# A change to a kernel

A Trainium2 kernel in raw Bass. Each change is traced through the code before it is run; then its result is given, and at the end why.

## The inputs

From the reference program:

~~~python
D_MODEL = 1024
BATCH = 1
SEQ = 256
DEPTH = 1
DEC_BATCH = 8
DEC_SEQ = 8
PAST_LEN = 1024
PAGE_SIZE = 128
N_META = 16
RMS_EPS = 1e-6
D_INNER = 2 * D_MODEL
SSD_HEADDIM = 64
SSD_HEADS = D_INNER // SSD_HEADDIM
SSD_GROUPS = 8
D_STATE = 128
CONV_W = 4
CONV_DIM = D_INNER + 2 * SSD_GROUPS * D_STATE
SSD_CHUNK = 128
ATTN_HEADS = 16
ATTN_KV_HEADS = 4
HEAD_DIM = 64
ATTN_REP = ATTN_HEADS // ATTN_KV_HEADS
ATTN_DIM = ATTN_HEADS * HEAD_DIM
KV_DIM = ATTN_KV_HEADS * HEAD_DIM
ATTN_SCALE = HEAD_DIM ** -0.5
Q_BLOCK = 128
FORGET_BIAS = 8.0
IN_DIM = D_INNER + CONV_DIM + SSD_HEADS + ATTN_DIM + 2 * KV_DIM + ATTN_HEADS + 2 * D_MODEL
N_EXPERT_GROUPS = 4
EXPERTS_PER_GROUP = 8
N_EXPERTS = N_EXPERT_GROUPS * EXPERTS_PER_GROUP
TOP_K = 2
D_EXPERT = 512
MOE_BLOCK = 128
kernel_name = 'hybrid_ssd_fox_hmoe_decoder_step'
~~~

The reference program's inputs, by name, type and shape:

~~~text
x_prompt: float32 [1, 256, 1024]
x_sample: float32 [8, 8, 1024]
cache_k: float32 [1, 80, 128, 4, 64]
cache_v: float32 [1, 80, 128, 4, 64]
cache_logf: float32 [1, 80, 128, 16]
state_ssm: float32 [1, 8, 32, 64, 128]
state_conv: float32 [1, 8, 3, 4096]
page_table: int32 [8, 8]
meta_tokens: float32 [16, 1024]
norm1_g: float32 [1, 1024]
w_in: float32 [1, 1024, 9776]
conv_w: float32 [1, 4, 4096]
conv_b: float32 [1, 4096]
dt_bias: float32 [1, 32]
a_log: float32 [1, 32]
d_skip: float32 [1, 32]
ssd_norm_g: float32 [1, 2048]
b_forget: float32 [1, 16]
w_ssd_br: float32 [1, 2048, 1024]
w_attn_br: float32 [1, 1024, 1024]
w_out: float32 [1, 1024, 1024]
norm2_g: float32 [1, 1024]
w_router_group: float32 [1, 1024, 4]
b_router_group: float32 [1, 4]
w_router_expert: float32 [1, 1024, 32]
b_router_expert: float32 [1, 32]
w_exp_gate: float32 [1, 32, 1024, 512]
w_exp_up: float32 [1, 32, 1024, 512]
w_exp_down: float32 [1, 32, 512, 1024]
final_norm_g: float32 [1024]
~~~

## The kernel

This version passes the check below. Parts that the changes do not touch are left out, as marked.

~~~python
import math
import concourse.bass as bass
from concourse import mybir
from contextlib import ExitStack
F32 = mybir.dt.float32
I32 = mybir.dt.int32
U32 = mybir.dt.uint32
ALU = mybir.AluOpType
ACT = mybir.ActivationFunctionType
AX = mybir.AxisListType
P = 128
D = 1024
KT = D // P
# ... lines 14 to 19 left out
T = LP + NS
ROWS = [128, 128, 80]
COL = [0, 128, 256]
# ... lines 23 to 40 left out
EPS = 1e-6
NEG = -1e30
NE = 32
DE = 512
BLK = 32
NOVER = 20
NBLK = NE + NOVER
UNROLL = 6
FULL = 4
NSEQ_BLK = NE + 1
# ... lines 51 to 55 left out
def setup_phase(nc, A, S, sem):
    with ExitStack() as ctx:
# ... lines 58 to 65 left out
        xsq = tsb("xsq", [P, D])
        xn = tsb("xn", [P, 3, D])
# ... lines 68 to 76 left out
        ps = [ctx.enter_context(nc.psum_tensor(f"ps{i}", [P, 512], F32)) for i in range(8)]
        x_in, par_in, w_in_ready, kv_out = sem("x_in"), sem("par_in"), sem("small_w_in"), sem("kv_out")
        consts, xn_ok, tr_ps, tr_ev = sem("consts"), sem("xn_ok"), sem("tr_ps"), sem("tr_ev")
        par_ps, par_ev = sem("par_ps"), sem("par_ev")
        ssq, rstd_ok = S["row_squares_ok"], S["row_rstd_ok"]
        dt_ps, kv_ps, dtf_ev, ab_exp, sp_exp, sp_ln = (sem("dt_ps"), sem("kv_ps"), sem("dtf_ev"), sem("ab_exp"),
                                                       sem("sp_exp"), sem("sp_ln"))
        dt_ok, kv_ev, cum_ps, cum_ev, kt_ps = (sem("dt_ok"), sem("kv_ev"), sem("cum_ps"), sem("cum_ev"),
                                               sem("kt_ps"))
# ... lines 86 to 88 left out
        def _(sp):
            xp = A["x_prompt"].rearrange("a s d -> (a s) d")
            sp.dma_start(S["xtok"][0:16, 0, :], A["meta_tokens"]).then_inc(x_in, 16)
            sp.dma_start(S["xtok"][16:128, 0, :], xp[0:112, :]).then_inc(x_in, 16)
            sp.dma_start(S["xtok"][:, 1, :], xp[112:240, :]).then_inc(x_in, 16)
            sp.dma_start(S["xtok"][0:64, 2, :], A["x_sample"].rearrange("a s d -> (a s) d")).then_inc(x_in, 16)
            sp.dma_start(S["xtok"][64:80, 2, :], xp[240:256, :]).then_inc(x_in, 16)
# ... lines 96 to 113 left out
        def _(pool):
# ... lines 115 to 156 left out
            for t, r in enumerate(ROWS):
                pool.wait_ge(ssq, t + 1)
                pool.tensor_scalar(ss[0:r, t:t + 1], ss[0:r, t:t + 1], 1.0 / D, EPS, ALU.mult, ALU.add)
# ... lines 160 to 162 left out
        def _(act):
# ... lines 164 to 173 left out
            for t, r in enumerate(ROWS):
                act.activation(xsq[0:r, :], S["xtok"][0:r, t, :], ACT.Square,
                               accum_out=ss[0:r, t:t + 1]).then_inc(ssq, 1)
# ... lines 177 to 180 left out
            act.activation(sp_e[:, :, :], sp_z[:, :, :], ACT.Exp, scale=-1.0).then_inc(sp_exp, 1)
# ... lines 182 to 192 left out
        def _(v):
            v.wait_ge(consts, 1)
            v.memset(small[:, :, :], 0.0).then_inc(consts, 1)
            for t, r in enumerate(ROWS):
                v.wait_ge(rstd_ok, t + 1)
                v.tensor_scalar(xn[0:r, t, :], S["xtok"][0:r, t, :], ss[0:r, t:t + 1], None,
# ... lines 199 to 208 left out
            for t, r in enumerate(ROWS):
                for h in range(2):
                    v.wait_ge(tr_ps, 2 * t + h + 1)
                    v.tensor_tensor(S["xnT"][:, 4 * h:4 * h + 4, COL[t]:COL[t] + r],
# ... lines 213 to 267 left out
        def _(pe):
# ... lines 269 to 288 left out
            for t, r in enumerate(ROWS):
                for k in range(KT):
                    mm = pe.matmul(ps[4 + t][0:r, :], S["xnT"][:, k, COL[t]:COL[t] + r], w_kvf[:, k, 0:512],
                                   start=(k == 0), stop=(k == KT - 1))
                mm.then_inc(kv_ps, 1)
                for w, c0, c1 in ((w_dt, 0, 32), (w_kvf, 512, 528)):
                    o = 64 * t + (0 if w is w_dt else 32)
                    for k in range(KT):
                        mm = pe.matmul(ps[0][0:r, o:o + c1 - c0], S["xnT"][:, k, COL[t]:COL[t] + r],
# ... lines 298 to 330 left out
            for p in range(2):
                for t, r in enumerate(ROWS):
                    mm = pe.transpose(ps[5 + p][:, COL[t]:COL[t] + r], S["k"][0:r, t, P * p:P * p + P],
                                      S["ident"][0:r, 0:r])
            mm.then_inc(kt_ps, 1)
def ssd_phase(nc, A, S, sem):
    with ExitStack() as ctx:
# ... lines 338 to 360 left out
        ps = [ctx.enter_context(nc.psum_tensor(f"psg{i}", [P, 512], F32)) for i in range(8)]
        wf_in, wz_in, h0_in = S["w_channels_in"], S["w_z_in"], sem("h0_in")
        z_ps, z_th, z_ev, f_ps, f_ev, f_pad, tap0, taps, f_th, silu, compact = (
            sem(n) for n in ("z_ps", "z_th", "z_ev", "f_ps", "f_ev", "f_pad", "tap0", "taps", "f_th", "silu",
                             "compact"))
        tok_ps, tok_ev, r4_ok, seg_ps, e4_ok, cb_ps, cbm_ok, m_ok, x_ok, b_ok = (
            sem(n) for n in ("tok_ps", "tok_ev", "r4_ok", "seg_ps", "e4_ok", "cb_ps", "cbm_ok", "m_ok", "x_ok",
                             "b_ok"))
        ht_ps, ht_ev, st_ps, hp_ok, y_ps, y_raw, y_sqd, y_rs, y_n, yt_ps, yt_ev = (
            sem(n) for n in ("ht_ps", "ht_ev", "st_ps", "hp_ok", "y_ps", "y_raw", "y_sqd", "y_rs", "y_n", "yt_ps",
                             "yt_ev"))
        hs_ps, hs_ev, hf_ps, hf_ev, states_sent, cv_ps, cv_ev, cv_sent = (
            sem(n) for n in ("hs_ps", "hs_ev", "hf_ps", "hf_ev", "states_sent", "cv_ps", "cv_ev", "cv_sent"))
        pool_passed = S["pool_passed"]
        zero_ok = sem("zero_ok")
# ... lines 376 to 420 left out
        def _(pool):
# ... lines 422 to 426 left out
            with pool.Fori(0, G) as g:
# ... lines 428 to 462 left out
                for t, r in enumerate(ROWS):
                    pool.wait_ge(y_sqd, 3 * g + t + 1)
                    pool.sem_inc(pool_passed)
                    pool.tensor_scalar(yss[0:r, t:t + 1], yss[0:r, t:t + 1], 1.0 / 256, EPS, ALU.mult, ALU.add)
# ... lines 467 to 470 left out
        def _(act):
            act.wait_ge(zero_ok, 1)
            def channels_out(g):
                for m in range(4):
# ... lines 475 to 482 left out
                    act.activation(xc[:, m, :], xp[:, m, 0:360], ACT.Identity,
                                   bias=S["conv_bh"][:, bass.ds(o, 1)],
                                   scale=S["conv_wh"][:, 0, bass.ds(o, 1)]).then_inc(tap0, 1)
            def chunks(g):
                act.wait_ge(taps, 4 * g + 4)
                act.activation(xt[:, :, :], xc[:, :, :], ACT.Tanh).then_inc(f_th, 1)
                for t, r in enumerate(ROWS):
                    act.wait_ge(z_ps, 3 * g + max(t + 1, 2))
                    src = ps[4 + t // 2][0:r, 256 * (t % 2):256 * (t % 2) + 256]
                    act.activation(zt[0:r, t, :], src, ACT.Tanh, scale=0.5).then_inc(z_th, 1)
# ... lines 493 to 503 left out
                for t, r in enumerate(ROWS):
                    act.wait_ge(y_raw, 3 * g + t + 1)
                    act.activation(ysq[0:r, :], y[0:r, t, :], ACT.Square,
                                   accum_out=yss[0:r, t:t + 1]).then_inc(y_sqd, 1)
                    act.drain()
            def y_out(g):
                for h in range(2):
                    act.wait_ge(yt_ps, 2 * g + h + 1)
                    act.activation(S["yT"][:, bass.ds(2 * g + h, 1), :], ps[6 + h][:, 0:T].unsqueeze(1), ACT.Identity,
                                   scale=S["gcol"][:, bass.ds(2 * g + h, 1)]).then_inc(yt_ev, 1)
# ... lines 514 to 521 left out
        def _(v):
            v.sem_inc(hs_ev, 2)
            v.wait_ge(zero_ok, 1)
            with v.Fori(0, G) as g:
# ... lines 526 to 563 left out
                for t, r in enumerate(ROWS):
                    v.wait_ge(y_ps, 3 * g + t + 1)
# ... lines 566 to 600 left out
        def _(pe):
# ... lines 602 to 611 left out
            def chunks(g):
                pe.wait_ge(wz_in, 16 * g + 16)
                for t, r in enumerate(ROWS):
                    for k in range(KT):
                        mm = pe.matmul(ps[4 + t // 2][0:r, 256 * (t % 2):256 * (t % 2) + 256],
                                       S["xnT"][:, k, COL[t]:COL[t] + r], wg[:, k, 512:768],
# ... lines 618 to 621 left out
                for t, r in enumerate(ROWS):
                    if t == 2:
                        pe.wait_ge(compact, 2 * g + 1)
                    for m in range(3):
                        src = xs[:, m, COL[t]:COL[t] + r] if t < 2 else xs2[:, m, :]
                        mm = pe.transpose(ps[t][0:r, P * m:P * m + P], src, idn[:, :])
                    mm.then_inc(tok_ps, 1)
                for t, r in enumerate(ROWS):
                    b_, c_ = ((xs[:, m, COL[t]:COL[t] + r] if t < 2 else xs2[:, m, :]) for m in (2, 3))
# ... lines 631 to 654 left out
                for t, r in enumerate(ROWS):
# ... lines 656 to 671 left out
                    mm.then_inc(y_ps, 1)
# ... lines 673 to 677 left out
                for a in range(2):
                    for b in range(2):
                        if 2 * a + b == 3:
                            pe.wait_ge(hf_ev, g + 1)
                        q = slice(32 * b, 32 * b + 32)
                        pe.matmul(ps[2 * a + b][:, :], xw[q, 2, P * a:P * a + P], bm[q, 4 * b:4 * b + 4, :],
                                  start=True, stop=True).then_inc(hs_ps, 1)
            def turn_y(g):
                for h in range(2):
                    for t, r in enumerate(ROWS):
                        pe.wait_ge(y_n, 3 * g + t + 1)
                        mm = pe.transpose(ps[6 + h][:, COL[t]:COL[t] + r], y[0:r, t, P * h:P * h + P],
# ... lines 690 to 715 left out
def attention_phase(nc, A, S, sem):
    with ExitStack() as ctx:
# ... lines 718 to 723 left out
        sc = tsb("scores", [P, 2, 3, T])
# ... lines 725 to 739 left out
        ps = [ctx.enter_context(nc.psum_tensor(f"psa{i}", [P, 512], F32)) for i in range(4)]
# ... lines 741 to 743 left out
        (wq_in, tab_in, lf_in, q_ps, q_ev, q_blk, pick_ok, s_ps, nm_ok, p_ok, pn_ok, pt_ps, pt_ev, o_ps,
         o_ev, kx_ok, zero_ok) = (sem(n) for n in (
             "wq_in", "tab_in", "lf_in", "q_ps", "q_ev", "q_blk", "pick_ok", "s_ps", "nm_ok",
             "p_ok", "p_normed", "pt_ps", "pt_ev", "o_ps", "o_ev", "kx_ok", "azero_ok"))
        (r_ps, r_ev, kt_ps2, kt_ev, kt_evb, cur_ok, ss_ps, m_ok2, e_ok, pp_ps, pp_ev, so_ps, so_ev, sot_ps,
         sot_ev) = (sem(n) for n in (
             "r_ps", "r_ev", "ktp_ps", "ktp_ev", "ktp_evb", "cur_ok", "ss_ps", "smax_ok", "sexp_ok", "pp_ps", "pp_ev",
             "so_ps", "so_ev", "sot_ps", "sot_ev"))
        cur_free = sem("cur_free")
        kv_half = [sem("kv_in_even"), sem("kv_in_odd")]
# ... lines 754 to 821 left out
        def _(act):
            act.sem_inc(o_ev, 1)
            act.wait_ge(zero_ok, 1)
            def q_out(t):
                act.wait_ge(q_ps, t + 1)
                for g2 in range(2):
                    q_ = slice(64 * g2, 64 * g2 + 64)
                    act.activation(qpad[q_, g2, :], ps[0][q_, 0:T], ACT.Copy, scale=HD ** -0.5).then_inc(q_ev, 1)
            def probs(t):
                for g2 in range(2):
                    for c in range(3):
# ... lines 833 to 835 left out
                        act.activation(sc[0:r, g2, c, 0:keys[c]], sc[0:r, g2, c, 0:keys[c]], ACT.Exp,
# ... lines 837 to 874 left out
        def _(v):
            v.sem_inc(cur_free, 1)
            v.memset(kx[:, :, :, :], 0.0)
            v.memset(sc[:, :, :, :], 0.0)
# ... lines 879 to 885 left out
            with v.Fori(0, 8) as t:
# ... lines 887 to 891 left out
                for g2 in range(2):
                    q_ = slice(64 * g2, 64 * g2 + 64)
# ... lines 894 to 897 left out
                for g2 in range(2):
                    h = head(t, g2)
                    v.wait_ge(s_ps, 2 * t + g2 + 1)
                    for c in range(3):
                        r, n = qrows[c], keys[c]
                        mask = (S["mask_d"][:, 128:256], S["mask_d"][:, :], S["mask_t"][:, :])[c]
                        v.scalar_tensor_tensor(sc[0:r, g2, c, 0:n], score_bank(g2, c),
                                               S["c_q"][0:r, c, bass.ds(h, 1)], mask, ALU.add, ALU.add)
                    v.drain()
                    for c in range(3):
                        r, n = qrows[c], keys[c]
                        v.tensor_reduce(nm[0:r, 3 * g2 + c:3 * g2 + c + 1], sc[0:r, g2, c, 0:n], AX.X, ALU.max,
                                        negate=True).then_inc(nm_ok, 1)
                for g2 in range(2):
# ... lines 912 to 916 left out
                    for c in range(3):
                        k = 3 * g2 + c
                        r, n = qrows[c], keys[c]
                        i = v.tensor_scalar(sc[0:r, g2, c, 0:n], sc[0:r, g2, c, 0:n], rs[0:r, k:k + 1], None, ALU.mult)
# ... lines 921 to 928 left out
            def o_out(s):
                v.wait_ge(sot_ps, s + 1)
                for g2 in range(2):
                    q_ = slice(64 * g2, 64 * g2 + 64)
# ... lines 933 to 935 left out
            def seq(s, last, next_):
# ... lines 937 to 947 left out
                if last:
# ... lines 949 to 965 left out
        def _(pe):
# ... lines 967 to 982 left out
            def outputs(t, u):
                for g2 in range(2):
                    pe.wait_ge(pn_ok, 2 * t + g2 + 1)
                    b = ps[5 + 2 * g2]
                    pe.transpose(b[:, 0:128], sc[:, g2, 0, 0:128], idn[:, :])
                    for j in range(2):
                        pe.transpose(b[:, 128 + 144 * j:256 + 144 * j], sc[:, g2, 1, P * j:P * j + P], idn[:, :])
                        pe.transpose(b[:, 256 + 144 * j:272 + 144 * j], sc[0:16, g2, 2, P * j:P * j + P],
                                     idn[0:16, 0:16])
                    pe.transpose(b[0:80, 416:432], sc[0:16, g2, 2, 256:336], idn[0:16, 0:16]).then_inc(pt_ps, 1)
# ... lines 993 to 1026 left out
            def seq_scores(s):
# ... lines 1028 to 1039 left out
                for b in range(2):
                    for a in range(2):
                        q_ = slice(64 * a, 64 * a + 64)
# ... lines 1043 to 1045 left out
            def seq_outputs(s, half, last):
# ... lines 1047 to 1054 left out
                if last:
                    pe.wait_ge(sot_ev, 2 * s)
                for b in range(NPG + 1):
                    for a in range(2):
                        q_, d = slice(64 * a, 64 * a + 64), slice(P * a, P * a + P)
# ... lines 1060 to 1083 left out
def load_gate(eng, A, S, h, e, done):
    load_half(eng, A, S, h, e, done, 0, "w_exp_gate")
def load_up(eng, A, S, h, e, done):
    load_half(eng, A, S, h, e, done, 1, "w_exp_up")
def load_half(eng, A, S, h, e, done, j, w):
    eng.dma_start(S["w_gate_up"][h][:, j, :, :], A[w].rearrange("a e (p t) f -> p (a e) t f", p=P)[
        :, bass.ds(e, 1)].rearrange("p o t f -> p (o t) f")).then_inc(done, 16)
def load_down(eng, A, S, h, e, done):
    eng.dma_start(S["w_down"][h][:, :, :], A["w_exp_down"].rearrange("a e (p t) d -> p (a e) t d", p=P)[
        :, bass.ds(e, 1)].rearrange("p o t d -> p (o t) d")).then_inc(done, 16)
class Carve:
    def __init__(self, ap, start, end):
        self.ap, self.at, self.end = ap, start, end
# ... lines 1097 to 1106 left out
def back_phase(nc, A, S, sem):
    with ExitStack() as ctx:
# ... lines 1109 to 1115 left out
        wo_flat = tsb("w_out_sb", [P, KT * D])
# ... lines 1117 to 1119 left out
        w_gu = [S["w_gate_up0"], w_mix[:, 0:2 * KT * DE].rearrange("p (j k f) -> p j k f", j=2, k=KT),
# ... lines 1121 to 1123 left out
        S["w_gate_up"], S["w_down"] = w_gu, w_dn
        wr, rbias, lg = tsb("w_router", [P, KT, 40]), tsb("router_bias", [P, 40]), tsb("router_logits", [P, 3, 40])
        columns = Carve(tsb("columns", [P, 24]), 0, 24)
        ss, rst, ss3, row_s, row_so, fmin, shift = (columns(n) for n in (6, 3, 4, 1, 1, 1, 1))
        g2row = tsb("norm2_row", [P, D])
# ... lines 1129 to 1142 left out
        eq, qs = tail(3, 2, BLK), tail(3, 3)
        cnt, cntm, fcand, fone, room, nb, pend, start = (tail(32) for i in range(8))
        late = tail(3, 32)
        past_mix = Carve(stretch, KT * T + 8 * T, KT * T + 16 * T)
        xg = [past_mix(KT, BLK) for h in range(2)]
        th, hg, hrow, ht = past_mix(P), past_mix(P), past_mix(P), past_mix(4, BLK)
        yr = [past_mix(256) for h in range(2)]
        sel2, wsel_o, rel, rel_o = past_mix(2, T), past_mix(T), past_mix(3, 2), past_mix(3, 2)
        tmp = past_mix(3, 32)
        past_o = Carve(stretch, KT * DE, KT * T + 8 * T)
        xT = past_o(KT, P)
        bef, orow = past_o(32), past_o(32)
        past_xT = Carve(stretch, KT * DE, KT * DE + KT * P)
        over, cmpb = past_xT(32, OVER_K), past_xT(NOVER, 32)
        past_hn = S["yT"][:, :, :].rearrange("p k t -> p (k t)")[:, 3 * D:16 * T]
        sw_bc = past_hn[:, 0:4 * T].rearrange("p (q t) -> p q t", q=4)
        wsel = [past_hn[:, (4 + h) * T:(5 + h) * T] for h in range(2)]
# ... lines 1160 to 1166 stand in the diff
        wb_half = [sem("merge_branches_even"), sem("merge_branches_odd")]
        (wo_in, wr_in, wp_ok, io_ok, g_ps, g_th, b_ps, mix_ok, mix_used, h_ps, h_ev, hn_ok, tr_ps, tr_ev, lg_ps, mk,
         rk_ps, gx, ge, ms_ok, g2_in) = (
            sem(n) for n in ("wo_in", "wr_in", "router_w_ok", "iotas", "gate_ps", "gate_th", "branch_ps", "mix_ok",
                             "mix_banks_free", "h_ps", "h_ev", "hn_ok", "xt_ps", "xt_ev", "logit_ps", "mask_ok",
                             "rank_ps", "exp_in", "exp_ok", "mean_square_ok", "norm2_in"))
        ssq, rs_ok = S["row_squares_ok"], S["row_rstd_ok"]
        gu_in, dn_in = S["gate_up_in"], S["down_in"]
        (order_ok, blk_ok, gate0_ps, part_ok, sel_ok, xr_ps, xt_ok, gu_ps, th_ok, ht_ok, y_ps, y_ev, rep_ok, bc_ps, ws_ok,
         row_ok, sa_ps, sb_ps, ea_ok, eb_ok, g_in, h_ok, sent) = (
# ... lines 1177 to 1183 stand in the diff
        win = A["w_in"].rearrange("a (t p) c -> p (a t) c", p=P)
        wsb = A["w_ssd_br"].rearrange("a (t p) c -> p (a t) c", p=P)
        wab = A["w_attn_br"].rearrange("a (u g r d) c -> g d (a u) r c", u=2, g=2, r=4)
        block = ctx.enter_context(nc.Block())
        def blocks_of(eng):
            eng.wait_ge(blk_ok, 1)
            return eng.value_load(S["blk_e"][0:1, NOVER:NOVER + 1], min_val=NE, max_val=NBLK)
        def in_order(eng, body, spare):
            for b in range(UNROLL):
                body(b, b, 0)
            nblk = blocks_of(eng)
            with eng.Fori(1, MAIN // UNROLL) as i:
                for u in range(UNROLL):
                    body(UNROLL * i + u, u, i)
            with eng.Fori(0, NOVER) as o:
                with eng.If(o + NE < nblk):
                    spare(o)
            for b in range(MAIN, NSEQ_BLK):
                body(b, b % UNROLL, b // UNROLL)
        @block.sync
        def _(sp):
            def load_merge(m, h):
                sp.dma_start(wm[h][:, 0:8, :], win[:, :, bass.ds(m * P + C_GS, P)]).then_inc(wg_half[h], 16)
                sp.dma_start(wm[h][:, 8:16, :], win[:, :, bass.ds(m * P + C_GS + D, P)]).then_inc(wg_half[h], 16)
# ... lines 1208 to 1220 left out
            load_gate(sp, A, S, 0, 0, gu_in[0])
            load_up(sp, A, S, 0, 0, gu_in[0])
            load_down(sp, A, S, 0, 0, dn_in[0])
            sp.wait_ge(b_ps, 7)
            load_gate(sp, A, S, 1, 1, gu_in[1])
            sp.wait_ge(b_ps, 8)
            load_up(sp, A, S, 1, 1, gu_in[1])
            load_down(sp, A, S, 2, 2, dn_in[2])
            sp.wait_ge(mix_ok, 8)
            load_down(sp, A, S, 1, 1, dn_in[1])
            sp.wait_ge(h_ps, 6)
            load_gate(sp, A, S, 2, 2, gu_in[2])
            load_up(sp, A, S, 2, 2, gu_in[2])
            sp.wait_ge(gate0_ps, 1)
            load_gate(sp, A, S, 0, 3, gu_in[0])
            sp.wait_ge(gu_ps, 1)
            load_up(sp, A, S, 0, 3, gu_in[0])
            sp.wait_ge(y_ps, 1)
            load_down(sp, A, S, 0, 3, dn_in[0])
            sp.wait_ge(hn_ok, 3)
            sp.dma_start(fg[:, :], A["final_norm_g"].partition_broadcast(P)).then_inc(g_in, 16)
            sp.wait_ge(order_ok, 1)
            def expert(p):
                return sp.value_load(S["order"][0:1, p:p + 1], min_val=0, max_val=NE - 1)
# ... lines 1245 to 1252 stand in the diff
                load(p, expert(p))
            nblk = blocks_of(sp)
            sp.wait_ge(gu_ps, MAIN)
            sp.wait_ge(y_ps, MAIN)
            sp.sem_inc(o_y, 1)
            with sp.Fori(0, NOVER) as o:
                with sp.If(o + NE < nblk):
                    e = sp.value_load(S["blk_e"][0:1, bass.ds(o, 1)], min_val=0, max_val=NE - 1)
                    sp.wait_ge(o_y, o + 1)
                    load_gate(sp, A, S, 1, e, o_gu_in)
                    load_up(sp, A, S, 1, e, o_gu_in)
                    load_down(sp, A, S, 1, e, o_dn_in)
            e = expert(MAIN + 1)
            sp.wait_ge(o_y, sp.value_load(S["blk_e"][0:1, NOVER + 1:NOVER + 2], min_val=1, max_val=NOVER + 1))
            load(MAIN + 1, e)
            for p in range(MAIN + 2, NE):
                load(p, expert(p))
# ... lines 1270 to 1280 stand in the diff
            pool.memset(wr[:, :, 4:8], 0.0)
            pool.memset(rbias[:, 4:8], NEG)
            pool.dma_start(wr[:, :, 0:4], A["w_router_group"].rearrange("a (t p) c -> p (a t) c", p=P)).then_inc(wr_in, 16)
            pool.dma_start(wr[:, :, 8:40], A["w_router_expert"].rearrange("a (t p) c -> p (a t) c", p=P)).then_inc(wr_in, 16)
            pool.dma_start(rbias[:, 0:4], A["b_router_group"][0, :].partition_broadcast(P)).then_inc(wr_in, 16)
            pool.dma_start(rbias[:, 8:40], A["b_router_expert"][0, :].partition_broadcast(P)).then_inc(wr_in, 16)
            pool.iota(it32i[:, :], pattern=[[1, 32]], base=0, channel_multiplier=0)
            pool.drain()
            pool.iota(itbi[:, :], pattern=[[1, NOVER]], base=0, channel_multiplier=0)
            pool.drain()
            for j in range(4):
                pool.iota(row_i[32 * j:32 * j + 32, :], pattern=[[0, 1]], base=0, channel_multiplier=1)
            pool.drain()
            pool.tensor_copy(it32[:, :], it32i[:, :])
            pool.tensor_copy(it32u[:, :], it32i[:, :])
            pool.tensor_copy(S["iota"][:, :], it32i[:, :])
            pool.tensor_copy(itb[:, :], itbi[:, :])
            pool.tensor_scalar(iotaq[:, :], it32i[:, :], -FAR, None, ALU.add)
            pool.tensor_scalar(lim[:, :], it32i[:, 0:OVER_K], float(BLK), BLK + 0.5, ALU.mult, ALU.add)
            pool.tensor_scalar(e32[:, :], it32i[:, :], float(BLK), None, ALU.mult)
            pool.memset(at_full[:, :], 0.0)
            pool.tensor_copy(row_s[:, :], row_i[:, :])
            pool.tensor_scalar(row_so[:, :], row_i[:, :], float(NSEQ_BLK * BLK), None, ALU.add)
            pool.drain()
            pool.memset(at_full[:, FULL:FULL + 1], 1.0)
            pool.tensor_scalar(e32[:, FULL + 1:32], e32[:, FULL + 1:32], float(BLK), None, ALU.add)
            pool.tensor_tensor(tri_lt[:, :], S["tri_le"][:, :], S["ident"][:, :], ALU.subtract).then_inc(io_ok, 1)
            pool.wait_ge(wr_in, 64)
            pool.tensor_tensor(wr[:, :, :], wr[:, :, :], bc(S["gcol"][:, 24:32].unsqueeze(2), [P, KT, 40]), ALU.mult).then_inc(wp_ok, 1)
            for t, r in enumerate(ROWS):
# ... lines 1311 to 1319 stand in the diff
            with act.Fori(0, 4) as i:
                for h in range(2):
                    m = 2 * i + h
                    for j in range(2):
                        act.wait_ge(g_ps, 2 * m + j + 1)
                        act.activation(th2[h][:, j, :], ps[4 * h + j][:, 0:T], ACT.Tanh, scale=0.5).then_inc(g_th, 1)
            def squares(t, h):
                r, d = ROWS[t], slice(512 * h, 512 * h + 512)
                act.wait_ge(h_ev, 2 * t + h + 1)
                act.activation(S["hn"][0:r, t, d], S["xtok"][0:r, t, d], ACT.Square, scale=1.0 / 32,
                               accum_out=ss[0:r, 2 * t + h:2 * t + h + 1]).then_inc(ssq, 1)
            def turned(t, h):
                r = ROWS[t]
                act.wait_ge(tr_ps, 2 * t + h + 1)
                act.activation(xT[:, 4 * h:4 * h + 4, 0:r],
                               ps[2 * t + h][:, :].rearrange("p (k c) -> p k c", c=P)[:, :, 0:r], ACT.Copy).then_inc(tr_ev, 1)
            for t in range(2):
                squares(t, 0)
# ... lines 1338 to 1341 left out
                turned(t, 1)
            squares(2, 0)
            act.wait_ge(lg_ps, 2)
            turned(2, 0)
            squares(2, 1)
            act.wait_ge(gx, 1)
            act.activation(eg, g4, ACT.Exp)
            act.activation(ee, dd, ACT.Exp).then_inc(ge, 1)
            def body(b, u, i):
                h = u % 2
                act.wait_ge(gu_ps, b + 1)
                act.activation(th, ph[h][:, 0:P], ACT.Tanh, scale=0.5).then_inc(th_ok, 1)
                act.wait_ge(y_ps, b + 1)
                act.activation(yr[h], py[h], ACT.Copy).then_inc(y_ev, 1)
            def spare(o):
                act.wait_ge(o_gu, o + 1)
                act.activation(th, ph[0][:, 0:P], ACT.Tanh, scale=0.5).then_inc(o_th, 1)
                act.wait_ge(o_y, o + 2)
# ... lines 1360 to 1369 stand in the diff
            v.memset(lg[:, :, :], 0.0)
            with v.Fori(0, 4) as i:
                for h in range(2):
                    m = 2 * i + h
                    v.wait_ge(g_th, 2 * m + 2)
                    v.wait_ge(b_ps, m + 1)
                    for j in range(2):
                        k = v.scalar_tensor_tensor(mx_[h][:, j, :], th2[h][:, j, :], 1.0, ps[4 * h + 2 + j][:, 0:T],
                                                   ALU.add, ALU.mult)
                    k.then_inc(mix_used, 1)
                    v.drain()
                    v.tensor_tensor(mixT[:, bass.ds(m, 1), :], mx_[h][:, 0, :].unsqueeze(1),
                                    mx_[h][:, 1, :].unsqueeze(1), ALU.add).then_inc(mix_ok, 1)
            def residual(t, h):
                r = ROWS[t]
                v.wait_ge(h_ps, 2 * t + h + 1)
                x = S["xtok"][0:r, t, 512 * h:512 * h + 512]
                v.scalar_tensor_tensor(x, ps[2 * t + h][0:r, :], 0.5, x, ALU.mult, ALU.add).then_inc(h_ev, 1)
            def rstd(t):
                r, c = ROWS[t], rst[0:ROWS[t], t:t + 1]
                v.wait_ge(ssq, 3 + 2 * t + 2)
                v.tensor_scalar(c, ss[0:r, 2 * t:2 * t + 1], ss[0:r, 2 * t + 1:2 * t + 2], EPS, ALU.add,
                                ALU.add).then_inc(ms_ok, 1)
            def normed(t):
                r = ROWS[t]
                v.wait_ge(rs_ok, 3 + t + 1)
                v.scalar_tensor_tensor(S["hn"][0:r, t, :], S["xtok"][0:r, t, :], rst[0:r, t:t + 1], g2row[0:r, :],
# ... lines 1397 to 1402 left out
            def choose(tiles):
                r, ts = (P, slice(0, 2)) if len(tiles) == 2 else (ROWS[2], slice(2, 3))
# ... lines 1405 to 1460 left out
            quick(slice(0, 2), 0).then_inc(part_ok, 1)
# ... lines 1462 to 1472 left out
            quick(slice(2, 3), 0).then_inc(sel_ok, 1)
# ... lines 1474 to 1479 left out
            def pick(h, r_, done):
# ... lines 1481 to 1486 left out
                v.tensor_tensor(sel[h][:, :, :], eq[:, :, 0, :], eq[:, :, 1, :], ALU.add).then_inc(done, 1)
                v.tensor_scalar(r_[:, :, :], r_[:, :, :], -float(BLK), None, ALU.add)
            def weigh(to, row, done):
# ... lines 1490 to 1494 left out
                v.tensor_tensor(to, sel2[:, 0, :], sel2[:, 1, :], ALU.add).then_inc(done, 1)
                v.tensor_scalar(row[:, :], row[:, :], float(BLK), None, ALU.add)
            def gathered(h, ready, n, done):
                v.wait_ge(ready, n)
                v.transpose(xg[h][:, :, :], px[:, 0:256].rearrange("p (s k) -> p k s", k=KT)).then_inc(done, 1)
            def hidden(h, done):
                v.scalar_tensor_tensor(hg, th, 1.0, ph[h][:, 0:P], ALU.add, ALU.mult)
                v.drain()
                v.scalar_tensor_tensor(hrow, hg, 0.5, ph[h][:, P:2 * P], ALU.mult, ALU.mult)
                v.drain()
                v.transpose(ht[:, :, :], hrow.rearrange("p (s k) -> p k s", k=4)).then_inc(done, 1)
            def add(t):
                r, c = ROWS[t], 256 * (t % 2)
                x = S["xtok"][0:r, t, :].rearrange("p (j d) -> p j d", j=4)
                return v.tensor_tensor(x, x, sc[0:r, :, c:c + 256], ALU.add)
            def add_a(ready, n, done):
                v.wait_ge(ready, n)
                add(0)
                add(1).then_inc(done, 1)
            def add_b(ready, n, done):
                v.wait_ge(ready, n)
                add(2).then_inc(done, 1)
# ... lines 1517 to 1534 left out
            def spare_blocks():
# ... lines 1536 to 1545 left out
                v.tensor_tensor(late[:, :, :], rank, bc(room.unsqueeze(1), [P, 3, 32]), ALU.is_ge)
# ... lines 1547 to 1549 left out
            def slots():
# ... lines 1551 to 1554 left out
                v.tensor_scalar(start, start, float(BLK), float(NSEQ_BLK * BLK), ALU.mult, ALU.add)
# ... lines 1556 to 1559 left out
                v.tensor_tensor(late[:, :, :], late[:, :, :], bc(start.unsqueeze(1), [P, 3, 32]), ALU.mult)
                v.drain()
                v.tensor_tensor(rank, rank, late[:, :, :], ALU.add)
# ... lines 1563 to 1569 left out
                v.tensor_scalar(rel_o, S["slot"][:, :, :], -float(NSEQ_BLK * BLK), None, ALU.add)
# ... lines 1571 to 1581 left out
            def spare_table():
# ... lines 1583 to 1587 left out
                v.tensor_scalar(S["blk_e"][:, 0:NOVER], bef[0:1, 0:NOVER], float(NE - 1), None, ALU.min)
                v.tensor_scalar(S["blk_e"][:, NOVER:NOVER + 1], pend[0:1, NE - 1:NE], float(NE), None, ALU.add)
                v.tensor_scalar(S["blk_e"][:, NOVER + 1:NOVER + 2], pend[0:1, NE - 1:NE], 1.0, None,
                                ALU.add).then_inc(blk_ok, 1)
            def body(b, u, i):
                h = u % 2
                static = isinstance(b, int)
                if static and b == 0:
                    fullest()
                    spare_blocks()
                v.wait_ge(th_ok, b + 1)
                hidden(h, ht_ok)
                if not (static and b == NSEQ_BLK - 1):
                    gathered(1 - h, xr_ps, b + 2, xt_ok)
                if static and b == 0:
                    slots()
                    pick(0, rel, sel_ok)
                    pair_weights()
                    spare_table()
                    return
                if static and b == 1:
                    v.wait_ge(bc_ps, 1)
                    v.tensor_copy(sw_bc, sc[:, :, 0:T])
                    weigh(wsel[0], row_s, ws_ok)
                    weigh(wsel[1], row_s, ws_ok)
                if not (static and b == NSEQ_BLK - 1):
                    add_a(sa_ps, b, ea_ok)
                if not (static and b >= NSEQ_BLK - 2):
                    pick(h, rel, sel_ok)
# ... lines 1617 to 1625 stand in the diff
                gathered(1, o_xr, o + 1, o_xt)
                v.wait_ge(o_th, o + 1)
                hidden(0, o_ht)
                add_a(o_sa, o + 1, o_ea)
                add_b(o_sb, o + 1, o_eb)
# ... lines 1631 to 1646 stand in the diff
                for h in range(2):
                    m = 2 * i + h
                    pe.wait_ge(wg_half[h], 32 * i + 32)
                    pe.wait_ge(mix_used, m + 1)
                    for j in range(2):
                        for k in range(KT):
                            mm = pe.matmul(ps[4 * h + j][:, 0:T], wm[h][:, 8 * j + k, :], S["xnT"][:, k, :],
                                           start=(k == 0), stop=(k == KT - 1))
                        mm.then_inc(g_ps, 1)
                    pe.wait_ge(wb_half[h], 80 * i + 80)
                    for k in range(16):
                        pe.matmul(ps[4 * h + 2][:, 0:T], wm[h][:, 16 + k, :], S["yT"][:, k, :], start=(k == 0),
                                  stop=(k == 15))
                    for k in range(8):
                        mm = pe.matmul(ps[4 * h + 3][:, 0:T], wm[h][:, 32 + k, :], S["oT"][:, k, :], start=(k == 0),
                                       stop=(k == 7))
                    mm.then_inc(b_ps, 1)
            def mixed(t, h):
                r = ROWS[t]
                for k in range(KT):
                    if t == 0 and h == 0 and k == KT - 1:
                        pe.wait_ge(mix_ok, 8)
                    mm = pe.matmul(ps[2 * t + h][0:r, :], mixT[:, k, COL[t]:COL[t] + r], wo[:, k, 512 * h:512 * h + 512],
                                   start=(k == 0), stop=(k == KT - 1))
                mm.then_inc(h_ps, 1)
            def turn(t, h):
                r = ROWS[t]
                pe.wait_ge(h_ev, 2 * t + h + 1)
                for k in range(4):
                    mm = pe.transpose(ps[2 * t + h][:, P * k:P * k + r],
                                      S["xtok"][0:r, t, P * (4 * h + k):P * (4 * h + k + 1)], S["ident"][0:r, 0:r])
# ... lines 1678 to 1712 left out
            def gather_rows(h, done, tiles=(0, 1, 2)):
                for t in tiles:
                    r = ROWS[t]
                    for j in range(4):
                        mm = pe.matmul(px[32 * j:32 * j + 32, 0:256], sel[h][0:r, t, :],
                                       S["hn"][0:r, t, 256 * j:256 * j + 256], start=(t == 0), stop=(t == 2))
                if done is not None:
                    mm.then_inc(done, 1)
            pe.wait_ge(part_ok, 1)
            pe.wait_ge(hn_ok, 2)
            gather_rows(0, None, (0, 1))
# ... lines 1724 to 1728 left out
            pe.wait_ge(sel_ok, 1)
            pe.wait_ge(hn_ok, 3)
            gather_rows(0, xr_ps, (2,))
            def gate_up(h, x, w, done):
                for k in range(KT):
                    for j in range(4):
                        mm = pe.matmul(ph[h][32 * j:32 * j + 32, :], xg[x][:, k, :],
                                       w_gu[w][:, :, k, P * j:P * j + P], start=(k == 0), stop=(k == KT - 1))
                mm.then_inc(done, 1)
            def gate_then_up(h, x, w, first, done):
                for c in range(2):
                    for k in range(KT):
                        for j in range(4):
                            mm = pe.matmul(ph[h][32 * j:32 * j + 32, P * c:P * c + P], xg[x][:, k, :],
                                           w_gu[w][:, c, k, P * j:P * j + P], start=(k == 0), stop=(k == KT - 1))
                    mm.then_inc((first, done)[c], 1)
            def down(h, w, done):
                for k in range(4):
                    for j in range(4):
                        mm = pe.matmul(py[h][32 * j:32 * j + 32, :], ht[:, k, :],
                                       w_dn[w][:, k, 256 * j:256 * j + 256], start=(k == 0), stop=(k == 3))
                mm.then_inc(done, 1)
            def scatter(h, tiles, done, by=None):
                for t in tiles:
                    r, c = ROWS[t], 256 * (t % 2)
                    for j in range(4):
                        q = slice(32 * j, 32 * j + 32)
# ... lines 1756 to 1776 stand in the diff
                        for j in range(2):
                            for t, r in enumerate(ROWS):
# ... lines 1779 to 1785 stand in the diff
                    scatter(1 - h, (0, 1), sa_ps)
                pe.wait_ge(ht_ok, b + 1)
                pe.wait_ge(dn_in[w], 16 * n + 16)
                down(h, w, y_ps)
                if static and b == 1:
# ... lines 1791 to 1806 stand in the diff
                pe.wait_ge(o_xt, o + 1)
                pe.wait_ge(o_gu_in, 32 * o + 32)
                gate_up(0, 1, 1, o_gu)
                pe.wait_ge(o_ht, o + 1)
                pe.wait_ge(o_dn_in, 16 * o + 16)
                down(0, 1, o_y)
                pe.wait_ge(o_ye, o + 1)
                scatter(0, (0, 1), o_sa, wsel_o)
                pe.wait_ge(o_ea, o + 1)
                scatter(0, (2,), o_sb, wsel_o)
                pe.wait_ge(o_eb, o + 1)
            in_order(pe, body, spare)
def build_layer(nc, A):
    with ExitStack() as ctx:
        S = {}
        def sem(name):
            return ctx.enter_context(nc.semaphore(name))
        def sb(name, shape, dt=F32, stack=ctx):
            S[name] = stack.enter_context(nc.sbuf_tensor(name, shape, dt))
        for name, shape in (("ident", [P, P]), ("ones", [P, P]), ("mhalf", [P, 4]), ("gcol", [P, 32]),
                            ("xtok", [P, 3, D]), ("yT", [P, 16, T]), ("topw", [P, 3, 2]), ("slot", [P, 3, 2]),
# ... lines 1828 to 1830 left out
        sb("order", [1, NE], I32)
        S["hn"] = S["yT"][:, :, :].rearrange("p k t -> p (k t)")[:, 0:3 * D].rearrange("p (t d) -> p t d", t=3)
        for name in ("pool_passed", "row_squares_ok", "row_rstd_ok", "w_channels_in", "w_z_in"):
            S[name] = sem(name)
        S["gate_up_in"] = [sem(f"gate_up_in{h}") for h in range(3)]
        S["down_in"] = [sem(f"down_in{h}") for h in range(3)]
        with ExitStack() as front:
# ... lines 1838 to 1845 left out
            with ExitStack() as mixers:
# ... lines 1847 to 1855 left out
                with ExitStack() as setup_sems:
# ... lines 1857 to 1861 left out
                    ssd_phase(nc, A, S, sem)
                attention_phase(nc, A, S, sem)
            with ExitStack() as experts:
                sb("w_gate_up0", [P, 2, KT, DE], stack=experts)
                sb("w_down0", [P, DE // P, D], stack=experts)
                back_phase(nc, A, S, sem)
# ... lines 1868 to 1871 left out
_OUTS = [("y_p", (1, 256, 1024)), ("y_s", (8, 8, 1024)), ("k_p", (1, 1, 272, 4, 64)), ("v_p", (1, 1, 272, 4, 64)),
# ... lines 1873 to 1891 left out
~~~

## The check

Each version is built for the chip and then run in the instruction-level simulator with its race detector on. The run must end, and the outputs must be finite and agree with the reference within bounds. A version can fail by a data race, a semaphore race, a deadlock, NaN or inf, wrong values, a read of memory that it has not written, or a refusal by the build. The simulator fills memory that was never written with NaN and refuses most reads of bytes that still belong to an earlier tile.

## Change 1, to the kernel above

~~~diff
--- before.py
+++ after.py
@@ -1160,7 +1160,8 @@
         xsq = w_dn[2][:, 0, :]
         ps_all = ctx.enter_context(nc.psum_tensor("psb", [P, 8, 512], F32))
         ps = [ps_all[:, i, :] for i in range(8)]
-        px, php, sc = ps[0], [ps[1], ps[2]], ps_all[:, 3:7, :]
+        px, php, sc = ps[7], [ps[0], ps[1]], ps_all[:, 3:7, :]
+        last = [ps_all[:, 3:5, :], ps_all[:, 5:7, :], ps_all[:, 1:3, :]]
         ph, py = [t[:, 0:256] for t in php], [t[:, 256:512] for t in php]
         rl, rk01, rk2 = [ps[6], ps[7], ps[2]], ps[3], ps[6]
         wg_half = [sem("merge_gates_even"), sem("merge_gates_odd")]
@@ -1177,7 +1178,8 @@
             sem(n) for n in ("order_ok", "spare_table_ok", "gate0_ps", "sel0_part_ok", "sel_ok", "xrow_ps", "xt_ok", "gu_ps",
                              "hth_ok", "ht_ok", "yb_ps", "yb_ev", "slot_rep_ok", "slot_bc_ps", "wsel_ok", "row_iota_ok",
                              "scatter_a_ps", "scatter_b_ps", "added_a", "added_b", "final_g_in", "h2_ok", "sent"))
-        out_ok = sem("out_ok")
+        out_ok, last_gate_in, last_up_in, last_ps, ms3_ok = (
+            sem(n) for n in ("out_ok", "last_gate_in", "last_up_in", "last_rows_ps", "last_mean_square_ok"))
         (o_gu_in, o_dn_in, o_sel, o_xr, o_xt, o_gu, o_th, o_ht, o_y, o_ye, o_sa, o_ea, o_sb, o_eb) = (
             sem("spare_" + n) for n in ("gate_up_in", "down_in", "sel_ok", "xrow_ps", "xt_ok", "gu_ps",
                                         "th_ok", "ht_ok", "y_ps", "y_ev", "scatter_a", "added_a", "scatter_b", "added_b"))
@@ -1245,8 +1247,8 @@
             def load(p, e):
                 past = p - 2 + (p - 3 >= FULL)
                 sp.wait_ge(gu_ps, past)
-                load_gate(sp, A, S, p % 3, e, gu_in[p % 3])
-                load_up(sp, A, S, p % 3, e, gu_in[p % 3])
+                load_gate(sp, A, S, p % 3, e, last_gate_in if p == NE - 1 else gu_in[p % 3])
+                load_up(sp, A, S, p % 3, e, last_up_in if p == NE - 1 else gu_in[p % 3])
                 sp.wait_ge(y_ps, past)
                 load_down(sp, A, S, p % 3, e, dn_in[p % 3])
             for p in range(4, MAIN + 1):
@@ -1270,11 +1272,8 @@
             yp = A["y_p"].rearrange("a s d -> (a s) d")
             sp.wait_ge(out_ok, 1)
             sp.dma_start(yp[0:112, :], S["xtok"][16:128, 0, :]).then_inc(sent, 16)
-            sp.wait_ge(out_ok, 2)
-            sp.dma_start(yp[112:240, :], S["xtok"][:, 1, :]).then_inc(sent, 16)
             sp.wait_ge(out_ok, 3)
             sp.dma_start(A["y_s"].rearrange("a s d -> (a s) d"), S["xtok"][0:64, 2, :]).then_inc(sent, 16)
-            sp.dma_start(yp[240:256, :], S["xtok"][64:80, 2, :]).then_inc(sent, 16)
             sp.wait_ge(sent, 64)
         @block.gpsimd
         def _(pool):
@@ -1311,9 +1310,7 @@
                 pool.wait_ge(ms_ok, t + 1)
                 pool.tensor_tensor(rst[0:r, t:t + 1], rst[0:r, t:t + 1], S["mhalf"][0:r, 0:1], ALU.pow).then_inc(rs_ok, 1)
             for t, r in enumerate(ROWS):
-                pool.wait_ge(ssq, 9 + t + 1)
-                pool.tensor_scalar(ss3[0:r, t:t + 1], ss3[0:r, t:t + 1], 1.0 / D, EPS, ALU.mult, ALU.add)
-                pool.drain()
+                pool.wait_ge(ms3_ok, t + 1)
                 pool.tensor_tensor(ss3[0:r, t:t + 1], ss3[0:r, t:t + 1], S["mhalf"][0:r, 0:1], ALU.pow).then_inc(rs_ok, 1)
         @block.scalar
         def _(act):
@@ -1360,10 +1357,15 @@
                 act.activation(yr[0], py[0], ACT.Copy).then_inc(o_ye, 1)
             in_order(act, body, spare)
             for t, r in enumerate(ROWS):
-                act.wait_ge(*((h_ok, 1), (ea_ok, NSEQ_BLK), (h_ok, 2))[t])
-                act.activation(xsq[0:r, :], S["xtok"][0:r, t, :], ACT.Square,
+                act.wait_ge(h_ok, t + 1)
+                act.activation(xsq[0:r, :], S["xtok"][0:r, t, :], ACT.Square, scale=1.0 / 32,
                                accum_out=ss3[0:r, t:t + 1]).then_inc(ssq, 1)
                 act.drain()
+            yp = A["y_p"].rearrange("a s d -> (a s) d")
+            act.wait_ge(out_ok, 2)
+            act.dma_start(yp[112:240, :], S["xtok"][:, 1, :]).then_inc(sent, 16)
+            act.wait_ge(out_ok, 3)
+            act.dma_start(yp[240:256, :], S["xtok"][64:80, 2, :]).then_inc(sent, 16)
         @block.vector
         def _(v):
             v.sem_inc(mix_used, 2)
@@ -1617,9 +1619,6 @@
                 if not (static and b == NSEQ_BLK - 1):
                     add_b(sb_ps, b, eb_ok)
                     weigh(wsel[1 - h], row_s, ws_ok)
-                if static and b == NSEQ_BLK - 2:
-                    add_a(sa_ps, b + 1, ea_ok)
-                    add_b(sb_ps, b + 1, eb_ok)
             def spare(o):
                 pick(0, rel_o, o_sel)
                 weigh(wsel_o, row_so, o_sel)
@@ -1631,16 +1630,23 @@
             gathered(0, xr_ps, 1, xt_ok)
             quick(slice(0, 3), 1).then_inc(sel_ok, 1)
             in_order(v, body, spare)
-            v.wait_ge(sa_ps, NSEQ_BLK)
-            add(0).then_inc(h_ok, 1)
-            add(1).then_inc(ea_ok, 1)
-            v.wait_ge(sb_ps, NSEQ_BLK)
-            add(2).then_inc(h_ok, 1)
             v.wait_ge(g_in, 16)
+            def mean_square(t):
+                r = ROWS[t]
+                v.wait_ge(ssq, 9 + t + 1)
+                v.tensor_scalar(ss3[0:r, t:t + 1], ss3[0:r, t:t + 1], EPS, None, ALU.add).then_inc(ms3_ok, 1)
+            for t, r in enumerate(ROWS):
+                v.wait_ge(last_ps, t + 1)
+                x = S["xtok"][0:r, t, :]
+                v.tensor_tensor(x, x, last[t][0:r, :, :].rearrange("p a c -> p (a c)"), ALU.add).then_inc(h_ok, 1)
+            mean_square(0)
+            mean_square(1)
             for t, r in enumerate(ROWS):
                 v.wait_ge(rs_ok, 6 + t + 1)
                 x = S["xtok"][0:r, t, :]
                 v.scalar_tensor_tensor(x, x, ss3[0:r, t:t + 1], fg[0:r, :], ALU.mult, ALU.mult).then_inc(out_ok, 1)
+                if t == 0:
+                    mean_square(2)
         @block.tensor
         def _(pe):
             with pe.Fori(0, 4) as i:
@@ -1756,21 +1762,48 @@
                         mm = pe.matmul(sc[0:r, j, c:c + 256], (wsel[h] if by is None else by)[q, COL[t]:COL[t] + r], yr[h][q, :],
                                        start=True, stop=True)
                 mm.then_inc(done, 1)
+            def last_rows(h, first, done):
+                for t in range(3):
+                    r = ROWS[t]
+                    for j in range(4):
+                        q = slice(32 * j, 32 * j + 32)
+                        mm = pe.matmul(last[t][0:r, j // 2, 256 * (j % 2):256 * (j % 2) + 256],
+                                       wsel[h][q, COL[t]:COL[t] + r], yr[h][q, :], start=first, stop=not first)
+                    if done is not None:
+                        mm.then_inc(done, 1)
             def body(b, u, i):
                 h = u % 2
                 static = isinstance(b, int)
                 past = 0 if static and b <= FULL else 1
                 w, n = (u - past) % 3, 2 * i + (u - past) // 3
-                late = static and b >= NSEQ_BLK - 2
+                final = static and b == NSEQ_BLK - 1
                 pe.wait_ge(xt_ok, b + 1)
+                if final:
+                    for c in range(2):
+                        pe.wait_ge((last_gate_in, last_up_in)[c], 16)
+                        for k in range(KT):
+                            for j in range(4):
+                                mm = pe.matmul(ph[h][32 * j:32 * j + 32, P * c:P * c + P], xg[h][:, k, :],
+                                               w_gu[w][:, c, k, P * j:P * j + P], start=(k == 0), stop=(k == KT - 1))
+                    mm.then_inc(gu_ps, 1)
+                    pe.wait_ge(eb_ok, b - 1)
+                    pe.wait_ge(y_ev, b)
+                    pe.wait_ge(ws_ok, b)
+                    last_rows(1 - h, True, None)
+                    pe.wait_ge(ht_ok, b + 1)
+                    pe.wait_ge(dn_in[w], 16 * n + 16)
+                    down(h, w, y_ps)
+                    pe.wait_ge(y_ev, b + 1)
+                    pe.wait_ge(ws_ok, b + 1)
+                    last_rows(h, False, last_ps)
+                    return
                 pe.wait_ge(gu_in[w], 32 * n + 32)
                 if static and b == 0:
                     gate_then_up(h, h, w, gate0_ps, gu_ps)
                 else:
                     gate_up(h, h, w, gu_ps)
-                if not (static and b == NSEQ_BLK - 1):
-                    pe.wait_ge(sel_ok, b + 2)
-                    gather_rows(1 - h, xr_ps)
+                pe.wait_ge(sel_ok, b + 2)
+                gather_rows(1 - h, xr_ps)
                 if static and b == 1:
                     pe.wait_ge(rep_ok, 1)
                     for q, src in enumerate((S["slot"], S["topw"])):
@@ -1779,7 +1812,7 @@
                                 mm = pe.matmul(sc[:, 2 * q + j, COL[t]:COL[t] + r], bc(src[0:r, t, j:j + 1], [r, P]),
                                                S["ident"][0:r, 0:r], start=True, stop=True)
                     mm.then_inc(bc_ps, 1)
-                elif not (static and b in (0, NSEQ_BLK - 1)):
+                elif not (static and b == 0):
                     pe.wait_ge(y_ev, b)
                     pe.wait_ge(ws_ok, b)
                     pe.wait_ge(eb_ok, b - 1)
@@ -1791,16 +1824,9 @@
                     pe.wait_ge(y_ev, 1)
                     pe.wait_ge(ws_ok, 1)
                     scatter(0, (0, 1), sa_ps)
-                if not (static and b in (0, NSEQ_BLK - 1)):
+                if not (static and b == 0):
                     pe.wait_ge(ea_ok, b)
                     scatter(1 - h, (2,), sb_ps)
-                if late:
-                    pe.wait_ge(y_ev, b + 1)
-                    pe.wait_ge(ws_ok, b + 1)
-                    pe.wait_ge(eb_ok, b)
-                    scatter(h, (0, 1), sa_ps)
-                    pe.wait_ge(ea_ok, b + 1)
-                    scatter(h, (2,), sb_ps)
             def spare(o):
                 pe.wait_ge(o_sel, 2 * o + 2)
                 gather_rows(0, o_xr)
~~~

### Trace

1. The diff, in order.
   - Banks: `px` moves from bank 0 to 7 and `php` from 1, 2 to 0, 1. `last` names bank pairs (3,4), (5,6), (1,2).
   - New semaphores are `last_gate_in`, `last_up_in`, `last_ps`, `ms3_ok`.
   - SP `load`: gate and up of p=31 signal the new semaphores. Two output DMAs leave SP for ACT.
   - Pool: the ss3 scaling goes away and it waits `ms3_ok`. ACT squares all tiles after `h_ok`, with scale 1/32.
   - Vector: the late adds at b=31 go, and the tail adds `last[t]` to `xtok` and EPS to ss3.
   - PE: `last_rows` and a `final` branch for b=32 arrive. The late scatters go.

2. Do the moved banks meet old contents? `rl` is banks 6, 7, 2, `rk01` bank 3, `rk2` bank 6. `px` in bank 7 overlays the tile 1 logits. The first gather waits `part_ok`, signalled by `quick(slice(0, 2), 0)`, which works on the chosen experts of tiles 0 and 1. The lines of `choose` are left out, but its result needs those logits. `ph[0]` in bank 0 held the turned tile 0, which ACT copied out before those logits. Nothing printed conflicts.

3. Loads. For p=31, past = 31-2+1 = 30, so `gu_ps` 30 covers blocks 0..29. Slot 31%3 = 1 was last used by p=28, which is block 29. Final b=32 through `in_order` has u=2, i=5, past=1, so w=1 and n=10. `dn_in[1]` must reach 176: p=1,4,...,31 is 11 loads, 176. `last_gate_in` and `last_up_in` get 16 each and are waited at 16. `gu_in[1]` ends at 320, and its last waiter is b=29, n = 2·4+(5-1)//3 = 9, which needs 320. Counts agree.

4. Counts going into the final branch. PE at b=31 scatters block 30, so `sa_ps` and `sb_ps` reach 31. Vector's `add_a` and `add_b` at b=31 bring `eb_ok` to 31. PE waits `eb_ok, b - 1` = 31. `ws_ok` has 2 at b=1 and one per body for b=1..31, so 33. PE waits 32, then 33. `y_ev` waits are 32 and 33, and ACT supplies 33. `sel_ok` and `xr_ps` are not used at b=32, and Vector skips `gathered` there. `ht_ok` 33 follows `hidden`. No cycle is seen.

5. Does `last_rows` write a bank someone still reads? Its first call has h=1 and writes banks 3,4,5,6,1,2. Banks 3..6 were last read by `add_b` of block 30, covered by `eb_ok` 31. Bank 1 holds `ph[1]` and `py[1]` of block 31. `y_ev` 32 means ACT copied `py[1]`, and that block's `down` had waited `ht_ok` 32, after Vector read `ph[1]`. Bank 2 is idle since the router. Bank 0, used by block 32, lies outside `last`. All closed by those waits.

6. Now the flags inside `last_rows`. The destination is `last[t][0:r, j // 2, 256 * (j % 2):...]`, so j=0 and j=1 share one 2 KiB bank and the same partitions, as do j=2 and j=3. First call, `first=True`, t=0, bank 3:
   - j=0: start clears the bits of the bank, writes columns 0..255 and sets their bits.
   - j=1: start clears the whole bank over quadrants 0..3 again, including the bits of columns 0..255, then writes and sets 256..511.
   
   The data of columns 0..255 stays, but with bits clear. The Trainium skill's page on PSUM says a `first_mm` clears bits over the whole bank times the written quadrants, and that a later matmul without it overwrites where a bit is clear.

7. Second call, `last_rows(h, False, last_ps)`, `start=False`, t=0.
   - j=0 on bank 3, columns 0..255: bits clear, so block 32's product overwrites block 31's.
   - j=1 on columns 256..511: bits set, so it adds.
   - j=2 behaves as j=0 in bank 4, and j=3 as j=1.
   
   Does anything between the calls set the bits again? Only `down(0, 1, y_ps)` runs on PE there, and it writes bank 0. Tiles 1 and 2 act alike, in banks 5,6 and 1,2; tile 2 has 80 rows, so quadrants 0..2. Hence columns 0..255 and 512..767 of every row lose block 31's weighted expert output.

8. Was this sharing harmless in the older `scatter`? There each matmul is start=True, stop=True and nothing accumulates, so cleared bits did not matter. `gate_up` and `down` put j on different quadrants, and the final gate/up finishes c=0 before c=1 starts. Only `last_rows` keeps two groups open in one bank and quadrant.

9. Is block 31 empty of tokens? 336 rows times 2 choices is 672 over 32 experts, about 21 each. Block 31 is position 30 of the order and takes up to 32 rows. How `order` is built is left out, but an empty expert is unlikely. Each affected token misses one of its two expert outputs in half of its columns, and `last[t]` is added once, so nothing restores it.

10. The tail. Vector's add waits `last_ps` t+1, incremented on j=3 of tile t. While it reads banks 3,4, PE writes 5,6 and then 1,2, disjoint. It takes one PSUM input, and `a c` merges contiguously to 1024 columns. ACT squares after `h_ok`. Squares of x/32 sum to sum/1024, equal to the removed 1/D scale. `ssq` is 9 beforehand and reaches 12. `mean_square(2)` runs after the t=0 output, whose `rs_ok` 7 needs only `ms3_ok` 1; Pool's last power then waits 3. No cycle.

11. `xsq` lies in `w_dn[2]`, whose matmuls finished before `last_ps`. `sent` gets two increments from SP and two from ACT, 64 in all. ACT's DMAs wait `out_ok` 2 and 3 for the tiles they read, and ACT's DMA is a hardware-queue issue, which is legal.

12. Weighing. Waits, banks and counts hold, so no race or hang is expected. The lost accumulation in step 7 happens on every schedule, stays finite because the bytes are written, and concerns a whole expert block. Wrong values in `y_p` and `y_s` are forecast. The remaining doubts are a nearly empty block 31 or loose bounds.

Verdict before the run: it gives wrong values (chance of passing: 7 in 100).

### Result

The version failed with a data race.

~~~text
PsumBankConflict: PSUM bank conflict (core 0): PE WRITE(psb) and the earlier PE WRITE(psb) both use PSUM bank 3, partitions 0-31, and nothing orders them: the earlier instruction is PE instruction #4714 and engine PE is only synchronized with PE instructions through #4649. PSUM collision: two Tensor Engine matmuls from different row tiles (stationary operands at SBUF partitions 0 and 32, tiling mode 32x128) write the same PSUM bank quadrant (partitions 0-127 and 0-127) without ordering. The PE array runs different row tiles of one tiling mode concurrently; on trn2 this is NRT error 1004 (PSUM_COLLISION) at 4 or more fp32 columns per matmul and silently wrong sums at 1-2 columns.
Prior Instruction I-7243 :  PE Matmult wait:S[wsel_ok]>=32 out=[dt.float32@psb_set+1536:[[4096, 128], [1, 256]]] in=[dt.float32@stretch_set+6656:[[8832, 32], [1, 256]], dt.float32@yT_set+4752:[[5376, 32], [1, 128]]] start_tensor_calc=True stop_tensor_calc=False tile_size=(32, 128) tile_position=(0, 0) 
Current Instruction I-7244 :  PE Matmult out=[dt.float32@psb_set+1792:[[4096, 128], [1, 256]]] in=[dt.float32@stretch_set+289280:[[8832, 32], [1, 256]], dt.float32@yT_set+176784:[[5376, 32], [1, 128]]] start_tensor_calc=True stop_tensor_calc=False tile_size=(32, 128) tile_position=(32, 0) 
~~~

## Why change 1 failed

Another version passed the same check. Against the failing version:

~~~diff
--- before.py
+++ after.py
@@ -1161,7 +1161,7 @@
         ps_all = ctx.enter_context(nc.psum_tensor("psb", [P, 8, 512], F32))
         ps = [ps_all[:, i, :] for i in range(8)]
         px, php, sc = ps[7], [ps[0], ps[1]], ps_all[:, 3:7, :]
-        last = [ps_all[:, 3:5, :], ps_all[:, 5:7, :], ps_all[:, 1:3, :]]
+        last = [sc[:, :, 0:256], sc[:, :, 256:512], ps_all[:, 1:3, :].rearrange("p b (u c) -> p (b u) c", u=2)]
         ph, py = [t[:, 0:256] for t in php], [t[:, 256:512] for t in php]
         rl, rk01, rk2 = [ps[6], ps[7], ps[2]], ps[3], ps[6]
         wg_half = [sem("merge_gates_even"), sem("merge_gates_odd")]
@@ -1178,8 +1178,8 @@
             sem(n) for n in ("order_ok", "spare_table_ok", "gate0_ps", "sel0_part_ok", "sel_ok", "xrow_ps", "xt_ok", "gu_ps",
                              "hth_ok", "ht_ok", "yb_ps", "yb_ev", "slot_rep_ok", "slot_bc_ps", "wsel_ok", "row_iota_ok",
                              "scatter_a_ps", "scatter_b_ps", "added_a", "added_b", "final_g_in", "h2_ok", "sent"))
-        out_ok, last_gate_in, last_up_in, last_ps, ms3_ok = (
-            sem(n) for n in ("out_ok", "last_gate_in", "last_up_in", "last_rows_ps", "last_mean_square_ok"))
+        out_ok, last_gate_in, last_up_in, last_ps, half_ps, ms3_ok = (
+            sem(n) for n in ("out_ok", "last_gate_in", "last_up_in", "last_rows_ps", "last_half_ps", "last_mean_square_ok"))
         (o_gu_in, o_dn_in, o_sel, o_xr, o_xt, o_gu, o_th, o_ht, o_y, o_ye, o_sa, o_ea, o_sb, o_eb) = (
             sem("spare_" + n) for n in ("gate_up_in", "down_in", "sel_ok", "xrow_ps", "xt_ok", "gu_ps",
                                         "th_ok", "ht_ok", "y_ps", "y_ev", "scatter_a", "added_a", "scatter_b", "added_b"))
@@ -1612,8 +1612,11 @@
                     v.tensor_copy(sw_bc, sc[:, :, 0:T])
                     weigh(wsel[0], row_s, ws_ok)
                     weigh(wsel[1], row_s, ws_ok)
-                if not (static and b == NSEQ_BLK - 1):
-                    add_a(sa_ps, b, ea_ok)
+                add_a(sa_ps, b, ea_ok)
+                if static and b == NSEQ_BLK - 1:
+                    v.wait_ge(sb_ps, b)
+                    x = S["xtok"][0:ROWS[2], 2, :].rearrange("p (j d) -> p j d", j=4)
+                    v.tensor_tensor(x, x, last[2][0:ROWS[2], :, :], ALU.add).then_inc(eb_ok, 1)
                 if not (static and b >= NSEQ_BLK - 2):
                     pick(h, rel, sel_ok)
                 if not (static and b == NSEQ_BLK - 1):
@@ -1636,9 +1639,9 @@
                 v.wait_ge(ssq, 9 + t + 1)
                 v.tensor_scalar(ss3[0:r, t:t + 1], ss3[0:r, t:t + 1], EPS, None, ALU.add).then_inc(ms3_ok, 1)
             for t, r in enumerate(ROWS):
-                v.wait_ge(last_ps, t + 1)
-                x = S["xtok"][0:r, t, :]
-                v.tensor_tensor(x, x, last[t][0:r, :, :].rearrange("p a c -> p (a c)"), ALU.add).then_inc(h_ok, 1)
+                v.wait_ge(last_ps, 1 + t // 2)
+                x = S["xtok"][0:r, t, :].rearrange("p (j d) -> p j d", j=4)
+                v.tensor_tensor(x, x, last[t][0:r, :, :], ALU.add).then_inc(h_ok, 1)
             mean_square(0)
             mean_square(1)
             for t, r in enumerate(ROWS):
@@ -1762,15 +1765,19 @@
                         mm = pe.matmul(sc[0:r, j, c:c + 256], (wsel[h] if by is None else by)[q, COL[t]:COL[t] + r], yr[h][q, :],
                                        start=True, stop=True)
                 mm.then_inc(done, 1)
-            def last_rows(h, first, done):
-                for t in range(3):
+            def last_rows(h, done01, done2, n):
+                for t, js in ((0, range(4)), (1, range(4)), (2, (0, 2)), (2, (1, 3))):
                     r = ROWS[t]
-                    for j in range(4):
+                    if t == 2 and js[0] == 1:
+                        pe.wait_ge(half_ps, n)
+                    for j in js:
                         q = slice(32 * j, 32 * j + 32)
-                        mm = pe.matmul(last[t][0:r, j // 2, 256 * (j % 2):256 * (j % 2) + 256],
-                                       wsel[h][q, COL[t]:COL[t] + r], yr[h][q, :], start=first, stop=not first)
-                    if done is not None:
-                        mm.then_inc(done, 1)
+                        mm = pe.matmul(last[t][0:r, j, :], wsel[h][q, COL[t]:COL[t] + r], yr[h][q, :], start=True,
+                                       stop=True)
+                    if t == 2 and js[0] == 0:
+                        mm.then_inc(half_ps, 1)
+                    elif t:
+                        mm.then_inc((done01, done2)[t - 1], 1)
             def body(b, u, i):
                 h = u % 2
                 static = isinstance(b, int)
@@ -1789,13 +1796,15 @@
                     pe.wait_ge(eb_ok, b - 1)
                     pe.wait_ge(y_ev, b)
                     pe.wait_ge(ws_ok, b)
-                    last_rows(1 - h, True, None)
+                    last_rows(1 - h, sa_ps, sb_ps, 1)
                     pe.wait_ge(ht_ok, b + 1)
                     pe.wait_ge(dn_in[w], 16 * n + 16)
                     down(h, w, y_ps)
                     pe.wait_ge(y_ev, b + 1)
                     pe.wait_ge(ws_ok, b + 1)
-                    last_rows(h, False, last_ps)
+                    pe.wait_ge(ea_ok, b)
+                    pe.wait_ge(eb_ok, b)
+                    last_rows(h, last_ps, last_ps, 2)
                     return
                 pe.wait_ge(gu_in[w], 32 * n + 32)
                 if static and b == 0:
~~~

The fault is in `last_rows`. `q = slice(32 * j, 32 * j + 32)` starts the stationary operand `wsel[h][q, ...]` on partition 32j, so each j is a different row tile. The output `last[t][0:r, j // 2, 256 * (j % 2):...]` puts j=0 and j=1 in one bank.

At the first call, t=0, I-7243 (tile position (0, 0), offset 1536 = bank 3, column 0, wait `wsel_ok` >= 32) is followed by I-7244 (position (32, 0), offset 1792 = bank 3, column 256). No semaphore stands between them.

The deciding rule is in the message and on the Trainium skill's PSUM page: different row tiles may not write one bank at once, disjoint columns included. The page measured error 1004 at 4 or more fp32 columns. Here there are 256, so a chip would be harmed too.

The repair cures it. For t=0 and t=1, `last` becomes slices of `sc`, so j has bank 3+j. For t=2, banks 1 and 2 take `js` (0, 2), and `pe.wait_ge(half_ps, n)` orders (1, 3) behind them: `half_ps` is raised by the j=2 matmul, and matmuls complete in program order. Before the second call, `pe.wait_ge(ea_ok, b)` and `pe.wait_ge(eb_ok, b)` order its writes behind Vector's reads.

The trace in hindsight. Steps 8 and 12 went wrong. What step 5 states holds, but it asked only whether other engines still read the banks. Step 6 stated that j=0 and j=1 share a bank, which is true, but the trace treated it only as a question of flags. Step 8 spoke as if the older `scatter` had the same sharing, and called it harmless because its matmuls are `start=True, stop=True`. What kept `scatter` free of this collision was `sc[0:r, j, c:c + 256]`, one bank per row tile. The printed `q` and `j // 2` showed the collision, and step 12's "no race" rested on that gap.

The second fault, steps 6 and 7, follows from the PSUM page: j=1's start clears the bits of j=0's columns, so block 31's half would be overwritten. Not run, since the race stopped first. The passing version lacks it: every `last_rows` matmul has `start=True, stop=True`, and Vector adds block 31 and block 32 separately. The load and semaphore counts of steps 3 and 4 hold.

To carry over. When a change packs outputs of matmuls whose stationary operands start at different multiples of 32 partitions, check that no two such row tiles of one tiling mode write one PSUM bank and quadrant without a wait or an explicit drain between them, even at disjoint columns. Check the written-bits separately if the groups accumulate.
